# A change to a kernel

A Trainium2 kernel in Tile. Each change is traced through the code before it is run; then its result is given, and at the end why.

## The inputs

From the reference program:

~~~python
D_MODEL = 1024
BATCH = 1
SEQ = 512
DEPTH = 2
N_EVEN = (DEPTH + 1) // 2
N_ODD = DEPTH // 2
EPS = 1e-6
GLA_HEADS = 4
GLA_DK = 64
GLA_DV = 128
GLA_RANK = 16
GLA_TAU = 16.0
GLA_CHUNK = 64
GLA_QK = GLA_HEADS * GLA_DK
GLA_V = GLA_HEADS * GLA_DV
SWA_HEADS = 8
SWA_KV_HEADS = 2
SWA_HEAD_DIM = 64
SWA_GROUP = SWA_HEADS // SWA_KV_HEADS
WINDOW = 128
SWA_BLOCK = 128
SWA_Q = SWA_HEADS * SWA_HEAD_DIM
SWA_KV = SWA_KV_HEADS * SWA_HEAD_DIM
N_BUCKETS = 32
MAX_DISTANCE = 128
IN_SPLITS = (GLA_QK, GLA_QK, GLA_V, GLA_V, GLA_RANK, SWA_Q, SWA_KV, SWA_KV)
IN_COLS = GLA_QK + GLA_QK + GLA_V + GLA_V + GLA_RANK + SWA_Q + SWA_KV + SWA_KV
MIX_OUT = GLA_V + SWA_Q
POOL_WINDOWS = (2, 4, 8, 16)
POOL_GROUP = D_MODEL // 4
D_FF = 4 * D_MODEL
kernel_name = "hybrid_gla_swa_pool_adaln"
_drawn_inputs = setup_inputs
def setup_inputs(seed: int = 0) -> dict:
    key = jax.random.key(seed)
    ks = jax.random.split(key, 17)
    f32 = jnp.float32
    nrm = lambda k, s: jax.random.normal(k, s, f32)
    return {
        "x": nrm(ks[0], (BATCH, SEQ, D_MODEL)),
        "c": nrm(ks[1], (BATCH, D_MODEL)),
        "norm_w": 1.0 + 0.05 * nrm(ks[2], (DEPTH, 2, D_MODEL)),
        "ada_w": nrm(ks[3], (DEPTH, 2, D_MODEL, 3 * D_MODEL)) * (0.5 * D_MODEL ** -0.5),
        "ada_b": 0.01 * nrm(ks[4], (DEPTH, 2, 3 * D_MODEL)),
        "attn_w_in": nrm(ks[5], (N_EVEN, D_MODEL, IN_COLS)) * D_MODEL ** -0.5,
        "gla_w_gate": nrm(ks[6], (N_EVEN, GLA_RANK, GLA_QK)) * GLA_RANK ** -0.5,
        "gla_b_gate": 0.1 * nrm(ks[7], (N_EVEN, GLA_QK)),
        "gla_norm_w": 1.0 + 0.05 * nrm(ks[8], (N_EVEN, GLA_DV)),
        "attn_sinks": 0.5 * nrm(ks[9], (N_EVEN, SWA_HEADS)),
        "attn_w_out": nrm(ks[10], (N_EVEN, MIX_OUT, D_MODEL)) * MIX_OUT ** -0.5,
        "rel_bias": 0.5 * nrm(ks[11], (N_BUCKETS, SWA_HEADS)),
        "pool_w": nrm(ks[12], (N_ODD, 4, POOL_GROUP, POOL_GROUP)) * POOL_GROUP ** -0.5,
        "pool_scale": 1.0 + 0.1 * nrm(ks[13], (N_ODD, D_MODEL)),
        "mlp_w1": nrm(ks[14], (DEPTH, D_MODEL, D_FF)) * D_MODEL ** -0.5,
        "mlp_w2": nrm(ks[15], (DEPTH, D_FF, D_MODEL)) * D_FF ** -0.5,
        "final_norm_w": 1.0 + 0.05 * nrm(ks[16], (D_MODEL,)),
    }
def setup_inputs(seed=0):
    import zlib
    import numpy as np
    out = dict(_drawn_inputs(seed))
    spreads = {}
    factors = {'gla_b_gate': 7.136,
     'gla_norm_w': 7.063,
     'attn_sinks': 8.0,
     'rel_bias': 2.931,
     'pool_scale': 3.237}
    for name, (base, spread) in spreads.items():
        noise = np.random.default_rng([zlib.crc32(name.encode()), seed]).standard_normal(out[name].shape)
        drawn = base * np.exp(spread * noise) if base else spread * noise
        out[name] = __import__('jax').numpy.asarray(drawn.astype(out[name].dtype))
    for name, factor in factors.items():
        out[name] = (out[name] * factor).astype(out[name].dtype)
    return out
~~~

## The kernel

This version passes the check below. Parts that the changes do not touch are left out, as marked.

~~~python
import math
from contextlib import ExitStack
import numpy as np
import concourse.bass as bass
import concourse.tile as tile
from concourse import mybir
from concourse.masks import make_identity
from concourse._compat import with_exitstack
F32 = mybir.dt.float32
F32R = mybir.dt.float32r
I32 = mybir.dt.int32
AF = mybir.ActivationFunctionType
ALU = mybir.AluOpType
AX = mybir.AxisListType
P = 128
T = 512
D = 1024
ND = D // P
NT = T // P
FF = 4096
FC = 512
NFC = FF // FC
EPS = 1e-6
LR = 384
RAW = 1024
HALF = T // 2
# ... lines 27 to 43 left out
def _bands():
    bands = np.zeros((P, 4, HALF), np.float32)
# ... lines 46 to 54 left out
class _InOrder:
    def __init__(self, tc, engine):
        self.tc, self.engine = tc, engine
# ... lines 58 to 61 left out
def trunk(ctx: ExitStack, tc: tile.TileContext, ins, out):
    nc = tc.nc
    V, S, G, TE = nc.vector, nc.scalar, nc.gpsimd, nc.tensor
    PSUM = bass.MemoryType.PSUM
    const = ctx.enter_context(tc.tile_pool(name="const", bufs=1))
    xpool = ctx.enter_context(tc.tile_pool(name="xpool", bufs=1))
    h_a = ctx.enter_context(tc.tile_pool(name="h_a", bufs=1))
    wraw = ctx.enter_context(tc.tile_pool(name="wraw", bufs=4))
    wsplit = ctx.enter_context(tc.tile_pool(name="wsplit", bufs=4))
# ... lines 71 to 73 left out
    ps_tp = ctx.enter_context(tc.tile_pool(name="ps_tp", bufs=1, space=PSUM))
# ... lines 75 to 77 left out
    def nm(s):
        uid[0] += 1
        return f"{s}_{uid[0]}"
    def mm_ps():
        return ps_mm.tile([P, 512], F32, tag="mm", name=nm("mm"))
    def sc_ps():
        return ps_sc.tile([P, 512], F32, tag="sc", name=nm("sc"))
    def tp_ps():
        return ps_tp.tile([P, 512], F32, tag="tp", name=nm("tp"))
    def po_ps():
        return ps_po.tile([P, 512], F32, tag="po", name=nm("po"))
    def ad_ps():
        return ps_ad.tile([P, 512], F32, tag="ad", name=nm("ad"))
    def wk(tag, shape, dt=F32, bufs=None):
        kw = {} if bufs is None else {"bufs": bufs}
        return work.tile(list(shape), dt, tag=tag, name=nm(tag), **kw)
    HALVES = (slice(0, HALF), slice(HALF, T))
    Q = _InOrder(tc, nc.sync)
    c_sb = const.tile([P, ND], F32, name="c_sb")
    Q.dma_start(c_sb, ins["c"][0].rearrange("(p k) -> p k", p=P))
    first = ExitStack()
    fpool = first.enter_context(tc.tile_pool(name="first", bufs=1))
    big = lambda name: fpool.tile([P, D], F32, tag="big", name=nm(name), bufs=14)
    wv00 = ins["ada_w"][0, 0].rearrange("(p k) n -> p k n", p=P)
    def ada_loads(j0, nj):
        w = nj * P
        kt_ = 1024 // (2 * w)
        tiles = []
        for k0 in range(0, ND, kt_):
            rv = big("adaw").rearrange("p (s k n) -> p s k n", s=2, k=kt_)
            for s in range(2):
                c0 = 1024 * s + j0 * P
                Q.dma_start(rv[:, s], wv00[:, k0 : k0 + kt_, c0 : c0 + w])
            tiles.append(rv)
        return tiles
    ada_first = ada_loads(0, 1)
    xin = [big("xin") for tb in range(NT)]
    for tb in range(NT):
        Q.dma_start(xin[tb], ins["x"][0, P * tb : P * tb + P, :])
    ident = const.tile([P, P], F32, name="ident")
    make_identity(nc, ident)
    rows = wk("acc", (P, T))
    rows_b, rows_v = rows[:, 0:P], rows[0:11, P : 2 * P]
    nc.scalar.dma_start(rows_b[0:96], ins["ada_b"].rearrange("l s (j p) -> (l s j) p", p=P))
    nc.scalar.dma_start(rows_b[96:P], ins["norm_w"].rearrange("l s (j p) -> (l s j) p", p=P))
    G.dma_start(rows_v[0:8], ins["pool_scale"].rearrange("l (j p) -> (l j) p", p=P))
    G.dma_start(rows_v[8:9], ins["gla_norm_w"])
    G.dma_start(rows_v[9:11], ins["gla_b_gate"].rearrange("l (j p) -> (l j) p", p=P))
    inv_d = const.tile([P, P], F32, name="inv_d")
    G.memset(inv_d, 1.0 / D)
    inv_v = const.tile([P, P], F32, name="inv_v")
    G.memset(inv_v, 1.0 / P)
    one_col = const.tile([P, 63], F32, name="one_col")
    G.memset(one_col, 0.0)
    G.memset(one_col[:, 31:32], 1.0)
    eps = const.tile([P, 1], F32, name="eps")
    G.memset(eps, EPS)
    S.preload_act_table_set("natural_log_exp_and_others")
    sc = const.tile([P, ND], F32, name="sc")
    ec = const.tile([P, ND], F32, name="ec")
    S.activation(ec, c_sb, AF.Exp, scale=-1.0)
    V.tensor_scalar(ec, ec, 1.0, None, op0=ALU.add)
    V.reciprocal(ec, ec)
    V.tensor_tensor(sc, c_sb, ec, op=ALU.mult)
    cols_b = const.tile([P, 96], F32, name="cols_b")
    cols_n = const.tile([P, 32], F32, name="cols_n")
    tp = tp_ps()[:, 0:P]
    TE.transpose(tp, rows_b, ident)
    S.copy(cols_b, tp[:, 0:96])
    V.tensor_scalar(cols_n, tp[:, 96:P], -0.5, None, op0=ALU.mult)
    cols_v = const.tile([P, 11], F32, name="cols_v")
    tp = po_ps()
    TE.transpose(tp[:, 0:11], rows_v, ident[0:11, 0:11])
    S.copy(cols_v, tp[:, 0:11])
    V.tensor_scalar(cols_v[:, 8:9], cols_v[:, 8:9], -0.5, None, op0=ALU.mult)
    gnw = cols_v[:, 8:9]
    bgate = lambda j: cols_v[:, 9 + j : 10 + j]
    x = [xpool.tile([P, T], F32, name=f"x{j}") for j in range(ND)]
    sqsum = {}
    def add_square(j, hf, n_, fast=False):
        new, xj = (lambda: wk("acc", (P, T))[:, 0:HALF]) if fast else (lambda: wk("sq", (P, HALF))), x[j][:, HALVES[hf]]
        if n_ == 0:
            sqsum[hf] = [wk("sqsum", (P, HALF))]
        elif n_ == 1 and fast:
            sqsum[hf].append(pp.tile([P, HALF], F32, tag="sqsum2", name=nm("sqsum2")))
        i = n_ % len(sqsum[hf])
        if n_ < len(sqsum[hf]) and (n_ == 0 or fast):
            S.activation(sqsum[hf][i], xj, AF.Square)
        else:
            sq = new()
            S.activation(sq, xj, AF.Square)
            e = V if i == 1 or n_ == ND - 1 else G
            e.tensor_tensor(sqsum[hf][i], sqsum[hf][i], sq, op=ALU.add)
        if n_ == ND - 1 and fast:
            V.tensor_tensor(sqsum[hf][0], sqsum[hf][0], sqsum[hf][1], op=ALU.add)
    def rsqrt2(ms, y0, u):
        S.activation(y0, ms, AF.Ln, bias=eps)
        S.activation(y0, y0, AF.Exp, scale=-0.5)
        S.activation(u, y0, AF.Square)
# ... lines 177 to 186 stand in the diff
            mods[l, s] = (const.tile([P, 24], F32, name=f"mod{l}{s}"), const.tile([P, ND], F32, name=f"amul{l}{s}"))
    ada_rows = const.tile([P, P], F32, name="ada_rows")
    G.memset(ada_rows, 0.0)
    def ada_sum(accs, m_view, b_view, n):
        ada_bias(ada_cross(accs, n), m_view, b_view)
    def ada_bias(ps, m_view, b_view):
        if len(m_view.shape) == 3:
            ps = ps.rearrange("p (s j) -> p s j", s=2)
        V.tensor_tensor(m_view, ps, b_view, op=ALU.add)
    def ada_cross(accs, n):
        ps = ad_ps()[:, 0:n]
        for j in range(n):
            for i, acc in enumerate(accs):
                TE.matmul(ps[:, j : j + 1], acc(j), one_col[:, 31:32], start=i == 0, stop=i == len(accs) - 1)
        return ps
    def ada_acc(acc, rv, sk, first):
        if first:
            V.tensor_scalar(acc, rv, sk, None, op0=ALU.mult)
        else:
            V.scalar_tensor_tensor(acc, rv, sk, acc, op0=ALU.mult, op1=ALU.add)
    def ada_cols(l, s, c0, share=1):
        mod, am = mods[l, s]
        acc = wk("acc", (P, T))
        wv = ins["ada_w"][l, s].rearrange("(p k) n -> p k n", p=P)
        for k0 in range(0, ND, 2):
            rt = wraw.tile([P, RAW], F32, tag="raw", name=nm("adaw"))
            rv = rt.rearrange("p (k n) -> p k n", k=2)
            nc.sync.dma_start(rv, wv[:, k0 : k0 + 2, c0 : c0 + 512])
            if k0 < ND - 2 * share:
                for k in range(2):
                    ada_acc(acc, rv[:, k], sc[:, k0 + k : k0 + k + 1], k0 + k == 0)
            else:
                for k in range(2):
                    S.mul(rv[:, k], rv[:, k], sc[:, k0 + k : k0 + k + 1])
                G.tensor_tensor(rv[:, 0], rv[:, 0], rv[:, 1], op=ALU.add)
                G.tensor_tensor(acc, acc, rv[:, 0], op=ALU.add)
        n_, o = c0 // 512, 8 * (2 * l + s)
        r = o + n_
        ps = ad_ps()[:, 0:P]
        for j in range(4):
            TE.matmul(ps[32 * j : 32 * j + 32], one_col[:, 31 - r : 63 - r], acc[:, j * P : (j + 1) * P],
                      start=True, stop=True)
        V.tensor_tensor(ada_rows, ada_rows, ps, op=ALU.add)
        if n_ == 5 or n_ == 3 and l == 0:
            n0 = 4 if l == 0 and n_ == 5 else 0
            ps = ad_ps()[:, 0 : 4 * (n_ + 1 - n0)]
            TE.matmul(ps, ada_rows, ident.rearrange("p (j c) -> p c j", c=32)[:, o + n0 : r + 1], start=True, stop=True)
            b0 = (l * 2 + s) * 24
            V.tensor_tensor(mod[:, 4 * n0 : 4 * n_ + 4], ps, cols_b[:, b0 + 4 * n0 : b0 + 4 * n_ + 4], op=ALU.add)
            if n0 == 0:
                b0 = (l * 2 + s) * 8
                V.scalar_tensor_tensor(am, mod[:, 8:16], 1.0, cols_n[:, b0 : b0 + 8], op0=ALU.add, op1=ALU.mult)
# ... lines 239 to 252 stand in the diff
        n = a * b
        rt = wraw.tile([P, RAW], F32, tag="raw", name=nm("w"))
        if parts == 1:
            nc.sync.dma_start(rt[:, :n].rearrange("p (a b) -> p a b", a=a), src)
        else:
            dst = rt[:, :n].rearrange("p (a c b) -> p a c b", a=a, c=parts)
            for i in range(parts):
                nc.sync.dma_start(dst[:, :, i], src[:, :, i])
        pool = wsplit
        if spare:
            turn[0] += 1
            if turn[0] % 6 >= 4:
                pool = spare[0]
        th = pool.tile([P, RAW], F32R, tag="wh", name=nm("wh"))
        tl = pool.tile([P, RAW], F32R, tag="wl", name=nm("wl"))
        S.copy(th[:, :n], rt[:, :n])
        lo.tensor_tensor(tl[:, :n], rt[:, :n], th[:, :n].bitcast(F32), op=ALU.subtract)
        return (
            th[:, :n].rearrange("p (a b) -> p a b", a=a),
            tl[:, :n].rearrange("p (a b) -> p a b", a=a),
        )
    def mm3(ps, wh, wl, ah, al, start, stop):
        TE.matmul(ps, wh, ah, start=start, stop=False)
        TE.matmul(ps, wh, al, start=False, stop=False)
        TE.matmul(ps, wl, ah, start=False, stop=stop)
    def x_update(j, ps, g, ts=slice(0, T)):
        V.scalar_tensor_tensor(x[j][:, ts], ps, g, x[j][:, ts], op0=ALU.mult, op1=ALU.add)
    def down_halves(tiles, ah, al, g, ks, between, squares=True):
        for hf, ts in enumerate(HALVES):
            for j in range(ND):
                ps = mm_ps()[:, 0:HALF]
                cs = slice(j % 2 * P, (j % 2 + 1) * P)
                wh, wl = tiles[j // 2]
                for i in range(ks):
                    mm3(ps, wh[:, i, cs], wl[:, i, cs], ah(i)[:, ts], al(i)[:, ts], i == 0, i == ks - 1)
                x_update(j, ps, g[:, j : j + 1], ts)
                if squares:
                    add_square(j, hf, j)
                else:
                    between(hf, j)
            if squares:
                between(hf)
    w_in = ins["attn_w_in"][0].rearrange("(k p) n -> p k n", p=P)
    late = ExitStack()
    mod00, am00 = mods[0, 0]
    hh, hl = new_h(h_a)
    V, S, G, TE = [_InOrder(tc, e) for e in (V, S, G, TE)]
    def w_loads(j0, nj):
        tiles = []
        for j in range(j0, j0 + nj):
            rt = big("w")
            Q.dma_start(rt[:, 0:768], w_in[:, j, 1552:2320])
            tiles.append(rt)
        return tiles
    def w_hi(raws):
        his = []
        for rt in raws:
            th = wsplit.tile([P, RAW], F32R, tag="wh", name=nm("wh"))
            S.copy(th[:, 0:768], rt[:, 0:768])
            his.append(th)
        return his
    def w_lo(raws, his):
        los = []
        for rt, th in zip(raws, his):
            tl = wsplit.tile([P, RAW], F32R, tag="wl", name=nm("wl"))
            G.tensor_tensor(tl[:, 0:768], rt[:, 0:768], th[:, 0:768].bitcast(F32), op=ALU.subtract)
            los.append(tl)
        return los
    def ada_on_dve(rvs, ks, acc, first):
        kt_ = ND // len(rvs)
        for k in ks:
            ada_acc(acc, rvs[k // kt_][:, :, k % kt_], sc[:, k : k + 1], first and k == ks[0])
    def ada_on_act(rvs, acc):
        for k in range(2):
            S.mul(rvs[0][:, :, k], rvs[0][:, :, k], sc[:, k : k + 1])
        G.tensor_tensor(acc, rvs[0][:, :, 0], rvs[0][:, :, 1], op=ALU.add)
    def ada_psum(nj, acc):
        return ada_cross([lambda j: acc[:, j // nj, j % nj * P : (j % nj + 1) * P]], 2 * nj)
    def ada_mod(j0, nj, ps):
        some = lambda t: t.rearrange("p (s j) -> p s j", s=2)[:, :, j0 : j0 + nj]
        ada_bias(ps, some(mod00[:, 0:16]), some(cols_b[:, 0:16]))
        js = slice(j0, j0 + nj)
        V.scalar_tensor_tensor(am00[:, js], mod00[:, 8 + j0 : 8 + j0 + nj], 1.0, cols_n[:, js],
                               op0=ALU.add, op1=ALU.mult)
    new_acc = lambda nj: wk("acc", (P, T))[:, : 2 * nj * P].rearrange("p (s n) -> p s n", s=2)
    acc = new_acc(1)
    ada_on_dve(ada_first, range(ND), acc, True)
# ... lines 340 to 342 left out
    rs00 = sc_ps()
    tps = [f() for f in (sc_ps, tp_ps, po_ps, mm_ps, mm_ps, mm_ps)]
    def x_in(tb, js):
        for j in js:
            TE.transpose(tps[j][:, tb * P : (tb + 1) * P], xin[tb][:, j * P : (j + 1) * P], ident)
    def rs_bcast(tb):
        TE.matmul(rs00[:, tb * P : (tb + 1) * P], ss[:, tb : tb + 1].broadcast_to([P, P]), ident, start=True, stop=True)
    def x_copy(j, e):
        e(x[j], tps[j])
    def rms_of(t0, t1, between=None):
        s_, y_ = ss[:, t0:t1], sy[:, t0:t1]
        V.tensor_scalar(s_, s_, 1.0 / D, EPS, op0=ALU.mult, op1=ALU.add)
        S.activation(y_, s_, AF.Ln)
        S.activation(y_, y_, AF.Exp, scale=-0.5)
        if between:
            between()
        V.tensor_tensor(s_, s_, y_, op=ALU.mult)
        V.tensor_tensor(s_, s_, y_, op=ALU.mult)
        V.scalar_tensor_tensor(s_, s_, 3.0, y_, op0=ALU.subtract, op1=ALU.mult)
    for tb in range(NT):
# ... lines 363 to 365 left out
        S.activation(sqx, xin[tb], AF.Square, accum_out=ss[:, tb : tb + 1])
# ... lines 367 to 369 left out
    for tb in range(NT):
# ... lines 371 to 375 left out
    def x_scaled(j):
        xr[j] = fpool.tile([P, T], F32, tag="xr", name=nm("xr"), bufs=4)
        V.tensor_tensor(xr[j], x[j], rs00, op=ALU.mult)
    def h_parts(j):
        S.activation(hh[j], xr[j], AF.Identity, bias=mod00[:, j : j + 1], scale=am00[:, j : j + 1])
        S.activation(xr[j], xr[j], AF.Identity, bias=mod00[:, j : j + 1], scale=am00[:, j : j + 1])
    def h_lo(j):
        G.tensor_tensor(hl[j], xr[j], hh[j].bitcast(F32), op=ALU.subtract)
# ... lines 384 to 391 left out
    def qkv(i, k_):
        j0, nj = stages[i]
        his, los = parts[i]
        for j in range(j0, j0 + nj):
            w, a = ((his, hh), (los, hh), (his, hl))[k_]
            for c in range(6):
                TE.matmul(qkv_ps[c], w[j - j0][:, c * P : (c + 1) * P], a[j], start=j == 0 and k_ == 0,
                          stop=j == ND - 1 and k_ == 2)
# ... lines 400 to 409 left out
        for tb in range(NT):
# ... lines 411 to 414 left out
    for i, (j0, nj) in enumerate(stages):
        js = range(j0, j0 + nj)
# ... lines 417 to 452 left out
    V, S, G, TE = nc.vector, nc.scalar, nc.gpsimd, nc.tensor
    first.close()
    with ExitStack() as st:
        gp_ = st.enter_context(tc.tile_pool(name="gla", bufs=1))
        gw = st.enter_context(tc.tile_pool(name="gla_w", bufs=2))
        swa_stack = ExitStack()
        sp = swa_stack.enter_context(tc.tile_pool(name="swa", bufs=1, side="right"))
# ... lines 460 to 475 left out
        G.affine_select(out=caus, in_=caus, compare_op=ALU.is_ge, fill=0.0, base=0,
                        pattern=[[0, 2], [1, P]], channel_multiplier=-1)
# ... lines 478 to 484 left out
        bias = [sp.tile([P, 4, 256], F32, name=f"bias{i}") for i in range(2)]
# ... lines 486 to 509 left out
        tp = tp_ps()
        for tb in range(NT):
# ... lines 512 to 515 left out
        def swa(n, kv):
            lo = 0 if n else 128
# ... lines 518 to 557 left out
        def proj(tiles, c0, m=P):
            ps = mm_ps()
            for k in range(ND):
                wh, wl, kk = tiles[k]
                mm3(ps[0:m], wh[:, kk, c0 : c0 + m], wl[:, kk, c0 : c0 + m], hh[k], hl[k], k == 0, k == ND - 1)
            return ps
        def load_cols(c0, n, per):
            by = []
            for k0 in range(0, ND, per):
                wh, wl = load_w(w_in[:, k0 : k0 + per, c0 : c0 + n], per, n, lo=G)
                by += [(wh, wl, i) for i in range(per)]
            return by
        def load_w_pair(i):
            by = []
            for k0 in (0, 4):
                src = w_in[:, k0 : k0 + 4, 0:512].rearrange("p k (b n) -> p k b n", b=2)
                wh, wl = load_w(src[:, :, :, i * P : (i + 1) * P], 4, 256, 2, lo=G)
# ... lines 575 to 583 left out
        def gates():
# ... lines 585 to 588 left out
            for i in range(2):
# ... lines 590 to 598 left out
                for c in range(8):
                    cs = slice(64 * c, 64 * c + 64)
# ... lines 601 to 613 left out
        def k_end(i):
            e = gw.tile([P, T], F32, tag="ga", name=nm("ke"))
            V.tensor_tensor(e.rearrange("p (n c) -> p n c", c=64), kt[i].rearrange("p (n c) -> p n c", c=64),
                            dec[i].unsqueeze(2).broadcast_to([P, 8, 64]), op=ALU.mult)
            tp = mm_ps()
            for tb in range(NT):
                TE.transpose(tp[:, tb * P : (tb + 1) * P], e[:, tb * P : (tb + 1) * P], ident)
            S.copy(kn[:, :, i * P : (i + 1) * P], tp.rearrange("p (a b) -> p a b", a=NT))
        def v_block(half, tbs):
            if tbs[0] == 0:
                wt["v"] = load_cols(512 + 256 * half, 256, 4)
            ps2 = mm_ps()
            for n_, tb in enumerate(tbs):
                ps = ps2[:, 256 * n_ : 256 * n_ + 256]
                for k in range(ND):
                    wh, wl, kk = wt["v"][k]
                    ah, al = hh[k][:, tb * P : (tb + 1) * P], hl[k][:, tb * P : (tb + 1) * P]
                    TE.matmul(ps, ah, wh[:, kk], start=k == 0, stop=False)
                    TE.matmul(ps, ah, wl[:, kk], start=False, stop=False)
                    TE.matmul(ps, al, wh[:, kk], start=False, stop=k == ND - 1)
# ... lines 634 to 659 left out
        h_b = ctx.enter_context(tc.tile_pool(name="h_b", bufs=1, side="right"))
# ... lines 661 to 667 left out
        oh, ol = new_h(h_a)
        carry = [None]
        def gla_intra(tb):
            ts_ = slice(tb * P, (tb + 1) * P)
            aT = lw.tile([P, 4, P], F32, tag="aT", name=nm("aT"))
            G.memset(aT, 0.0)
            for o in range(2):
                ps = sc_ps().rearrange("p (h i) -> p h i", h=4)
                for i in range(2):
                    TE.matmul(ps[:, i], kt[i][rows2[o], ts_], qt[i][rows2[o], ts_], start=True, stop=True)
                V.copy_predicated(aT[:, 2 * o : 2 * o + 2], caus.bitcast(I32), ps[:, 0:2])
            return aT
        def gla_state(tb):
            state = carry[0]
            states = [state]
            for cc in range(2):
# ... lines 684 to 687 left out
                pd = tp_ps()
                for h in range(4):
                    TE.matmul(pd[rows2[h % 2], (h // 2) * P : (h // 2 + 1) * P],
                                     kn[tk, tb, h * 64 : h * 64 + 64], gv[tb][tk, h * P : (h + 1) * P],
                                     start=True, stop=True)
                new = gw.tile([P, 256], F32, tag="state", name=nm("state"), bufs=4)
                if state is None:
                    V.tensor_copy(new, pd[:, 0:256])
                else:
                    for i in range(2):
                        V.scalar_tensor_tensor(new[:, i * P : (i + 1) * P], state[:, i * P : (i + 1) * P],
                                               dec[i][:, c : c + 1], pd[:, i * P : (i + 1) * P],
                                               op0=ALU.mult, op1=ALU.add)
                state = new
                states.append(state)
            carry[0] = state
            return [(cc, states[cc]) for cc in range(2) if states[cc] is not None]
        def gla_out(tb, aT, inter):
            ts_ = slice(tb * P, (tb + 1) * P)
            on = lw.tile([P, T], F32, tag="on", name=nm("on"))
            sq = gw.tile([P, T], F32, tag="ga", name=nm("osq"))
            for o in range(2):
                po = po_ps()[:, 0:256]
                for i in range(2):
                    h = 2 * i + o
                    TE.matmul(po[:, i * P : (i + 1) * P], gv[tb][:, h * P : (h + 1) * P], aT[:, 2 * o + i],
                                     start=True, stop=not inter)
                    for n_, (cc, s_) in enumerate(inter):
                        TE.matmul(po[:, i * P + 64 * cc : i * P + 64 * cc + 64],
                                         s_[rows2[o], i * P : (i + 1) * P],
                                         qt[i][rows2[o], tb * P + 64 * cc : tb * P + 64 * cc + 64],
                                         start=False, stop=n_ == len(inter) - 1)
                cs = slice(256 * o, 256 * o + 256)
                S.activation(sq[:, cs], po, AF.Square)
                S.mul(on[:, cs], po, gnw)
            pm = sc_ps()
            TE.matmul(pm, inv_v, sq, start=True, stop=True)
            rs = rsqrt2(pm, gw.tile([P, T], F32, tag="gm", name=nm("gy")), gw.tile([P, T], F32, tag="ga", name=nm("gu")))
            V.tensor_tensor(on, on, rs, op=ALU.mult)
            on4 = on.rearrange("p (h t) -> p h t", h=4)
            V.tensor_tensor(on4, on4, gg[:, :, ts_], op=ALU.mult)
            for o in range(2):
                for i in range(2):
                    h, cs = 2 * i + o, slice((2 * o + i) * P, (2 * o + i + 1) * P)
                    S.copy(oh[h][:, ts_], on[:, cs])
                    V.tensor_tensor(ol[h][:, ts_], on[:, cs], oh[h][:, ts_].bitcast(F32), op=ALU.subtract)
        w_out = ins["attn_w_out"][0].rearrange("(k p) n -> p k n", p=P)
        def swa_out(jp):
            wh, wl = load_w(w_out[:, 4:8, jp * 256 : jp * 256 + 256], 4, 256, lo=G)
            for j in (2 * jp, 2 * jp + 1):
                ps = mm_ps()
                cs = slice(j % 2 * P, (j % 2 + 1) * P)
                for i in range(4):
                    mm3(ps, wh[:, i, cs], wl[:, i, cs], oh[4 + i], ol[4 + i], i == 0, i == 3)
                x_update(j, ps, mod00[:, 16 + j : 17 + j])
# ... lines 743 to 746 left out
        for i in range(4):
            S.copy(oh[4 + i], osw[i])
            G.tensor_tensor(ol[4 + i], osw[i], oh[4 + i].bitcast(F32), op=ALU.subtract)
        for tb in range(NT):
            nxt = (gla_intra(tb + 1), gla_state(tb + 1)) if tb + 1 < NT else None
            with tc.issue_after(log_exp.ins):
                gla_out(tb, aT, inter)
            if nxt:
                aT, inter = nxt
            swa_out(tb)
            ada_cols(0, 1, 1024 + 512 * tb)
        tiles = [load_w(w_out[:, 0:4, jp * 256 : jp * 256 + 256], 4, 256) for jp in range(4)]
        h = new_h(h_b)
        def h_half(hf):
            rs = rstd(hf)
            for j in range(ND):
                make_h(0, 1, h, j, HALVES[hf], rs)
        down_halves(tiles, lambda i: oh[i], lambda i: ol[i], mod00[:, 16:24], 4, h_half)
# ... lines 765 to 864 stand in the diff
        if c <= 6:
            ada_cols(1, 0, 512 * (c - 1))
            ada_cols(1, 1, 512 * (c - 1))
    pool_stack = ExitStack()
    pp = pool_stack.enter_context(tc.tile_pool(name="poolm", bufs=1))
    gs = const.tile([P, ND], F32, name="gs")
    mod10, am10 = mods[1, 0]
    band_h = pp.tile([P, 4, HALF], F32R, name="band_h")
    first_h = pp.tile([P, 4, PAD], F32R, name="first_h")
    first_l = pp.tile([P, 4, PAD], F32R, name="first_l")
# ... lines 875 to 882 stand in the diff
        rt = wraw.tile([P, RAW], F32, tag="raw", name=nm("band"))
        rv = rt.rearrange("p (g n) -> p g n", g=4)
        nc.sync.dma_start(rv, ins["bands"])
        S.copy(band_h, rv)
        rt = wraw.tile([P, RAW], F32, tag="raw", name=nm("band"))
        rv = rt[:, 0 : 4 * PAD].rearrange("p (g n) -> p g n", g=4)
        nc.sync.dma_start(rv, ins["band_starts"])
        S.copy(first_h, rv)
        V.tensor_tensor(first_l, rv, first_h.bitcast(F32), op=ALU.subtract)
        V.tensor_tensor(gs, mod10[:, 16:24], cols_v[:, 0:8], op=ALU.mult)
        S.copy(shift_h, mod10[:, 0:8])
        V.tensor_tensor(shift_l, mod10[:, 0:8], shift_h.bitcast(F32), op=ALU.subtract)
        pw = ins["pool_w"][0].rearrange("g (k p) n -> p (g k) n", p=P)
        for g in range(4):
            if g % 2 == 0:
                rt = wraw.tile([P, RAW], F32, tag="raw", name=nm("pw"))
                nc.sync.dma_start(rt.rearrange("p (a b) -> p a b", a=4), pw[:, 2 * g : 2 * g + 4])
                ps = sc_ps()
            rv = rt[:, g % 2 * T : (g % 2 + 1) * T]
            wh, wl = h_tile(4 + g, True, "pwh"), h_tile(4 + g, False, "pwl")
            S.copy(wh, rv)
            V.tensor_tensor(wl, rv, wh.bitcast(F32), op=ALU.subtract)
            o = ps[:, g % 2 * 256 : (g % 2 + 1) * 256]
            for k in range(2):
                j = 2 * g + k
                pw_h[j], pw_l[j] = [t_[:, 256 * k : 256 * k + 256] for t_ in (wh, wl)]
                for i, (sh, w) in enumerate(((shift_h, pw_h), (shift_h, pw_l), (shift_l, pw_h))):
# ... lines 910 to 946 stand in the diff
        if hf:
            for u in (u_h, u_l):
                mms.append((ps[:, 0:PAD], u[b0 - 1, g][:, cs], band_h[:, g, P : P + PAD]))
        else:
            for u, r in ((u_h, first_h), (u_h, first_l), (u_l, first_h)):
                mms.append((ps[:, 0:PAD], u[0, g][:, cs], r[:, g]))
        for u in (u_h, u_l):
# ... lines 954 to 978 stand in the diff
    ss = fp.tile([P, 24], F32, name="ss", bufs=1)
    outs = {}
    def finish(hf, j):
        for tb in (2 * hf, 2 * hf + 1):
            if j % 4 == 0:
                outs[tb, j // 4] = sc_ps() if j < 4 else (tp_ps if tb % 2 else po_ps)()
            TE.transpose(outs[tb, j // 4][:, j % 4 * P : (j % 4 + 1) * P], x[j][:, tb * P : (tb + 1) * P], ident)
            if j in (3, 6, 7):
                c, c0, c1 = {3: (0, 0, 512), 6: (1, 0, 384), 7: (2, 384, 512)}[j]
                S.activation(wk("acc", (P, T))[:, c0:c1], outs[tb, j // 4][:, c0:c1], AF.Square,
                             accum_out=ss[:, 4 * tb + c : 4 * tb + c + 1])
            if j == ND - 1:
                r, y = ss[:, 16 + tb : 17 + tb], ss[:, 20 + tb : 21 + tb]
                V.reduce_sum(r, ss[:, 4 * tb : 4 * tb + 3], axis=AX.X)
                V.tensor_scalar(r, r, 1.0 / D, EPS, op0=ALU.mult, op1=ALU.add)
                S.activation(y, r, AF.Ln)
                S.activation(y, y, AF.Exp, scale=-0.5)
                V.scalar_tensor_tensor(r, r, y, y, op0=ALU.mult, op1=ALU.mult)
                V.tensor_scalar(r, r, -0.5, 1.5, op0=ALU.mult, op1=ALU.add)
                V.tensor_tensor(r, r, y, op=ALU.mult)
                o = wraw.tile([P, RAW], F32, tag="raw", name=nm("o"))
                for q in range(2):
# ... lines 1001 to 1007 stand in the diff
    import concourse.bacc as bacc
    from concourse.bass_utils import run_bass_kernel_spmd
    nc = bacc.Bacc("TRN2", target_bir_lowering=False, num_devices=1)
    given = {name: np.ascontiguousarray(inputs[name]) for name in _INS}
    given["bucket_rows"] = _bucket_rows()
    given["bands"], given["band_starts"] = _bands()
    arrays, aps = {}, {}
    for name, a in given.items():
        arrays[f"in_{name}"] = a
        aps[name] = nc.dram_tensor(f"in_{name}", a.shape, mybir.dt.from_np(a.dtype), kind="ExternalInput").ap()
# ... lines 1018 to 1022 left out
~~~

## The check

Each version is built for the chip and then run in the instruction-level simulator with its race detector on. The run must end, and the outputs must be finite and agree with the reference within bounds. A version can fail by a data race, a semaphore race, a deadlock, NaN or inf, wrong values, a read of memory that it has not written, or a refusal by the build. The simulator fills memory that was never written with NaN and refuses most reads of bytes that still belong to an earlier tile. Tile gives a tile its slot at its first write; tiles of one tag take their slots in the order in which the code first writes them, while other ready work may be reordered; a deadlock over slots is found when the kernel is built.

## Change 1, to the kernel above

~~~diff
--- before.py
+++ after.py
@@ -177,10 +177,14 @@
         V.scalar_tensor_tensor(u, ms, EPS, u, op0=ALU.add, op1=ALU.mult)
         V.scalar_tensor_tensor(u, u, 3.0, y0, op0=ALU.subtract, op1=ALU.mult)
         return u
-    def rstd(hf):
-        ps = ad_ps()[:, 0:HALF]
-        TE.matmul(ps, inv_d, sqsum[hf][0], start=True, stop=True)
-        return rsqrt2(ps, wk("rs_y", (P, HALF)), wk("rs_u", (P, HALF)))
+    def rstd(hf, cols=HALF):
+        ps = ad_ps()[:, 0:cols]
+        if cols == HALF:
+            TE.matmul(ps, inv_d, sqsum[hf][0], start=True, stop=True)
+        else:
+            for b in range(cols):
+                TE.matmul(ps[:, b : b + 1], sqsum[hf][0][:, b * P : (b + 1) * P], inv_d[:, 0:1], start=True, stop=True)
+        return rsqrt2(ps, wk("rs_y", (P, HALF))[:, 0:cols], wk("rs_u", (P, HALF))[:, 0:cols])
     mods = {}
     for l in range(2):
         for s in range(2):
@@ -239,14 +243,19 @@
     def new_h(pool):
         return ([pool.tile([P, T], F32R, tag=f"hh{j}", name=nm("hh")) for j in range(ND)],
                 [pool.tile([P, T], F32R, tag=f"hl{j}", name=nm("hl")) for j in range(ND)])
-    def make_h(l, s, h, j, ts, rs):
+    def make_h(l, s, h, j, ts, rs, mix=False):
         mod, am = mods[l, s]
-        hh, hl = h
         t = wk("ht", (P, HALF))
-        V.scalar_tensor_tensor(t, x[j][:, ts], am[:, j : j + 1], rs, op0=ALU.mult, op1=ALU.mult)
-        S.activation(hh[j][:, ts], t, AF.Identity, bias=mod[:, j : j + 1])
-        V.scalar_tensor_tensor(hl[j][:, ts], t, mod[:, j : j + 1], hh[j][:, ts].bitcast(F32),
-                               op0=ALU.add, op1=ALU.subtract)
+        hj, lj, shift, scale = h[0][j][:, ts], h[1][j][:, ts], mod[:, j : j + 1], am[:, j : j + 1]
+        if mix and j % 2:
+            V.tensor_tensor(t, x[j][:, ts], rs, op=ALU.mult)
+            S.activation(hj, t, AF.Identity, bias=shift, scale=scale)
+            S.activation(t, t, AF.Identity, bias=shift, scale=scale)
+            G.tensor_tensor(lj, t, hj.bitcast(F32), op=ALU.subtract)
+        else:
+            V.scalar_tensor_tensor(t, x[j][:, ts], scale, rs, op0=ALU.mult, op1=ALU.mult)
+            S.activation(hj, t, AF.Identity, bias=shift)
+            V.scalar_tensor_tensor(lj, t, shift, hj.bitcast(F32), op0=ALU.add, op1=ALU.subtract)
     spare = []
     turn = [0]
     def load_w(src, a, b, parts=1, lo=V):
@@ -765,100 +774,74 @@
         late.close()
     gp = ctx.enter_context(tc.tile_pool(name="mlp", bufs=2))
     spare.append(ctx.enter_context(tc.tile_pool(name="wsplit2", bufs=2)))
-    def mlp(l, h, after, filler, squares=True):
-        hh, hl = h
-        gate = mods[l, 1][0][:, 16:24]
-        w1 = ins["mlp_w1"][l].rearrange("(k p) f -> p k f", p=P)
-        w2 = ins["mlp_w2"][l].rearrange("(f p) d -> p f d", p=P)
-        def act(gh, gl, f, ts, ps):
+    class Mlp:
+        def __init__(self, l, h):
+            self.h, self.gate = h, mods[l, 1][0][:, 16:24]
+            self.w1 = ins["mlp_w1"][l].rearrange("(k p) f -> p k f", p=P)
+            self.w2 = ins["mlp_w2"][l].rearrange("(f p) d -> p f d", p=P)
+        def new_g(self):
+            return (gp.tile([P, 4, T], F32R, tag="gh", name=nm("gh")), gp.tile([P, 4, T], F32R, tag="gl", name=nm("gl")))
+        def act(self, g, f, ts, ps):
+            gh, gl = g
             r = gp.tile([P, T], F32, tag="r", name=nm("r"))[:, 0 : ts.stop - ts.start]
             S.activation(r, ps, AF.Relu)
             S.activation(gh[:, f, ts], r, AF.Square)
             V.tensor_tensor(r, r, r, op=ALU.mult)
             V.tensor_tensor(gl[:, f, ts], r, gh[:, f, ts].bitcast(F32), op=ALU.subtract)
-        def new_g():
-            return (gp.tile([P, 4, T], F32R, tag="gh", name=nm("gh")), gp.tile([P, 4, T], F32R, tag="gl", name=nm("gl")))
-        def up_first():
-            gs = [new_g(), new_g()]
-            tiles = {(fp, k0): load_w(w1[:, k0 : k0 + 4, 256 * fp : 256 * fp + 256], 4, 256, lo=V)
-                     for fp in range(3) for k0 in (0, 4)}
-            def mm_up(ps, f, k, ts):
-                wh, wl = tiles[f // 2, k // 4 * 4]
-                cs = slice(f % 2 * P, (f % 2 + 1) * P)
-                mm3(ps, wh[:, k % 4, cs], wl[:, k % 4, cs], hh[k][:, ts], hl[k][:, ts], k == 0, k == ND - 1)
-            for ts in HALVES:
-                new = (tp_ps, po_ps) if l == 0 else (mm_ps, mm_ps)
-                banks = [e() for e in new]
-                view = lambda f: banks[f % 2][:, f // 2 % 2 * HALF : (f // 2 % 2 + 1) * HALF]
+        def load_first(self, lo):
+            self.gs = [self.new_g(), self.new_g()]
+            self.first = {(fp, k0): load_w(self.w1[:, k0 : k0 + 4, 256 * fp : 256 * fp + 256], 4, 256, lo=lo)
+                          for fp in range(3) for k0 in (0, 4)}
+        def up_part(self, ps, f, k, ts):
+            (hh, hl), (wh, wl) = self.h, self.first[f // 2, k // 4 * 4]
+            cs = slice(f % 2 * P, (f % 2 + 1) * P)
+            mm3(ps, wh[:, k % 4, cs], wl[:, k % 4, cs], hh[k][:, ts], hl[k][:, ts], k == 0, k == ND - 1)
+        def up_half(self, hf, wide, banks):
+            ts = HALVES[hf]
+            for fs in [range(wide)] + [[f] for f in range(wide, 6)]:
+                pss = [banks()[:, 0:HALF] for f in fs]
                 for k in range(ND):
-                    for f in range(2):
-                        mm_up(view(f), f, k, ts)
-                for f in range(2):
-                    act(*gs[0], f, ts, view(f))
-                for f in range(2, 6):
-                    if f == 4 or f == 5 and l == 0:
-                        banks[f % 2] = new[f % 2]()
-                    elif f == 5:
-                        view = lambda f: banks[0][:, HALF:T]
-                    for k in range(ND):
-                        mm_up(view(f), f, k, ts)
-                    act(*gs[f // 4], f % 4, ts, view(f))
-            return gs
-        def up(c, g=None):
-            gh, gl = g or new_g()
-            for f in range(2 if g else 0, 4):
+                    for ps, f in zip(pss, fs):
+                        self.up_part(ps, f, k, ts)
+                for ps, f in zip(pss, fs):
+                    self.act(self.gs[f // 4], f % 4, ts, ps)
+        def up(self, c, g=None):
+            hh, hl = self.h
+            f0 = 2 if g else 0
+            g = g or self.new_g()
+            for f in range(f0, 4):
                 if f % 2 == 0:
                     by = []
                     for k0 in (0, 4):
                         c0 = c * FC + f * P
-                        wh, wl = load_w(w1[:, k0 : k0 + 4, c0 : c0 + 256], 4, 256)
+                        wh, wl = load_w(self.w1[:, k0 : k0 + 4, c0 : c0 + 256], 4, 256)
                         by += [(wh, wl, i) for i in range(4)]
                 ps = mm_ps()
                 cs = slice(f % 2 * P, (f % 2 + 1) * P)
                 for k in range(ND):
                     wh, wl, kk = by[k]
                     mm3(ps, wh[:, kk, cs], wl[:, kk, cs], hh[k], hl[k], k == 0, k == ND - 1)
-                act(gh, gl, f, slice(0, T), ps)
-            return gh, gl
-        def down(c, gh, gl):
+                self.act(g, f, slice(0, T), ps)
+            return g
+        def down(self, c, g):
+            gh, gl = g
             for j in range(ND):
                 if j % 2 == 0:
-                    wh, wl = load_w(w2[:, 4 * c : 4 * c + 4, j * P : j * P + 256], 4, 256)
+                    wh, wl = load_w(self.w2[:, 4 * c : 4 * c + 4, j * P : j * P + 256], 4, 256)
                 ps = mm_ps()
                 cs = slice(j % 2 * P, (j % 2 + 1) * P)
                 for f in range(4):
                     mm3(ps, wh[:, f, cs], wl[:, f, cs], gh[:, f], gl[:, f], f == 0, f == 3)
-                x_update(j, ps, gate[:, j : j + 1])
-        def down_last(gs):
-            tiles = {}
-            for hf, js in enumerate((range(ND), (2, 3, 4, 5, 6, 7, 0, 1))):
-                ts = HALVES[hf]
-                for n_, j in enumerate(js):
-                    if hf == 0 or j < 2:
-                        tiles[j] = load_w(w2[:, 24:32, j * P : (j + 1) * P], 8, P, lo=G)
-                    wh, wl = tiles[j]
-                    ps = mm_ps()[:, 0:HALF]
-                    for f in range(8):
-                        gh, gl = gs[f // 4]
-                        mm3(ps, wh[:, f], wl[:, f], gh[:, f % 4, ts], gl[:, f % 4, ts], f == 0, f == 7)
-                    x_update(j, ps, gate[:, j : j + 1], ts)
-                    add_square(j, hf, n_)
-                    after[0](hf, j)
-                after[1](hf)
-        prev, g1 = up_first()
-        for c in range(1, NFC):
-            g = up(c, g1 if c == 1 else None)
-            if c < NFC - 1 or not squares:
-                down(c - 1, *prev)
-            filler(c)
-            gs, prev = (prev, g), g
-        if squares:
-            down_last(gs)
-            return
-        c = NFC - 1
-        tiles = [load_w(w2[:, 4 * c : 4 * c + 4, jp * 256 : jp * 256 + 256], 4, 256) for jp in range(4)]
-        gh, gl = prev
-        down_halves(tiles, lambda i: gh[:, i], lambda i: gl[:, i], gate, 4, after, squares)
+                x_update(j, ps, self.gate[:, j : j + 1])
+        def middle(self, last, filler):
+            gs = self.gs
+            for c in range(1, NFC):
+                g = self.up(c, gs[1] if c == 1 else None)
+                if c > 1:
+                    gs.append(g)
+                if c - 1 < last:
+                    self.down(c - 1, gs[c - 1])
+                filler(c)
     def filler0(c):
         if c == 7:
             pool_load()
@@ -875,8 +858,11 @@
     shift_w = pp.tile([P, 4, 256], F32, name="shift_w")
     shift_h = pp.tile([P, ND], F32R, name="shift_h")
     shift_l = pp.tile([P, ND], F32R, name="shift_l")
-    pw_h, pw_l, u_h, u_l, u_ps, h1 = {}, {}, {}, {}, {}, []
-    bank4 = lambda g: (sc_ps, sc_ps, tp_ps, po_ps)[g]()
+    pw_h, pw_l, u_h, u_l, u_parts, u_ps = {}, {}, {}, {}, {}, {}
+    four = [0]
+    def bank4():
+        four[0] += 1
+        return (sc_ps, sc_ps, tp_ps, po_ps)[(four[0] - 1) % 4]()
     def h_tile(i, hi, name):
         return h_a.tile([P, T], F32R, tag=f"{'hh' if hi else 'hl'}{i}", name=nm(name))
     def pool_load():
@@ -910,37 +896,35 @@
                     TE.matmul(o, sh[:, j : j + 1].broadcast_to([P, P]), w[j], start=k + i == 0, stop=k + i == 3)
             if g % 2:
                 S.copy(shift_w[:, g - 1 : g + 1].rearrange("p g n -> p (g n)"), ps)
-    def pool_in(hf, j):
-        if not h1:
-            h1.append(new_h(h_b))
-        ts, g, am = HALVES[hf], j // 2, am10[:, j : j + 1]
-        part = lambda lo, j_: h1[0][lo][j_][:, HALVES[1]]
-        S.mul(part(0, j), x[j][:, ts], am)
-        V.scalar_tensor_tensor(part(1, j), x[j][:, ts], am, part(0, j).bitcast(F32), op0=ALU.mult, op1=ALU.subtract)
-        if j % 2 == 0:
-            return
-        ps = u_ps[hf, g] = bank4(g if hf == 0 else (g - 1) % 4)
+    part = lambda lo, j: h1[lo][j][:, HALVES[1]]
+    def pool_a(hf, j):
+        V.scalar_tensor_tensor(part(1, j), x[j][:, HALVES[hf]], am10[:, j : j + 1], part(0, j).bitcast(F32),
+                               op0=ALU.mult, op1=ALU.subtract)
+    def pool_in(hf, g):
+        ps = u_ps[hf, g] = bank4()
         for b in range(2):
             tb, o = slice(b * P, (b + 1) * P), ps[:, 256 * b : 256 * b + 256]
-            for j_ in (j - 1, j):
-                a_h, a_l = part(0, j_)[:, tb], part(1, j_)[:, tb]
-                TE.matmul(o, a_h, pw_h[j_], start=j_ < j, stop=False)
-                TE.matmul(o, a_h, pw_l[j_], start=False, stop=False)
-                TE.matmul(o, a_l, pw_h[j_], start=False, stop=j_ == j)
-    def pool_scale_u(hf, g, rs):
-        ps = u_ps[hf, g]
+            for j in (2 * g, 2 * g + 1):
+                a_h, a_l = part(0, j)[:, tb], part(1, j)[:, tb]
+                TE.matmul(o, a_h, pw_h[j], start=j % 2 == 0, stop=False)
+                TE.matmul(o, a_h, pw_l[j], start=False, stop=False)
+                TE.matmul(o, a_l, pw_h[j], start=False, stop=j % 2 == 1)
+    def pool_scale_u(hf, g):
+        ps, rs = u_ps[hf, g], rs_u[hf]
         th, tl = h_tile(4 * hf + g, True, "uh"), h_tile(4 * hf + g, False, "ul")
         for b in range(2):
             o = ps[:, 256 * b : 256 * b + 256]
             V.scalar_tensor_tensor(o, o, rs[:, b : b + 1], shift_w[:, g], op0=ALU.mult, op1=ALU.add)
+            u_h[2 * hf + b, g], u_l[2 * hf + b, g] = [t_[:, 256 * b : 256 * b + 256] for t_ in (th, tl)]
         S.copy(th, ps)
-        V.tensor_tensor(tl, ps, th.bitcast(F32), op=ALU.subtract)
-        for b in range(2):
-            u_h[2 * hf + b, g], u_l[2 * hf + b, g] = [t_[:, 256 * b : 256 * b + 256] for t_ in (th, tl)]
-    def pool_out(hf, n, ps):
+        u_parts[hf, g] = th, tl
+    def pool_lo_u(hf, g):
+        th, tl = u_parts[hf, g]
+        V.tensor_tensor(tl, u_ps[hf, g], th.bitcast(F32), op=ALU.subtract)
+    def pool_out(hf, n):
         g, b0 = n // 2, 2 * hf
         cs = slice(n % 2 * P, (n % 2 + 1) * P)
-        ps = ps[:, n % 2 * HALF : (n % 2 + 1) * HALF]
+        ps = out_ps[hf, n] = bank4()[:, 0:HALF]
         mms = []
         for u in (u_h, u_l):
             mms.append((ps, u[b0, g][:, cs], band_h[:, g]))
@@ -954,25 +938,72 @@
             mms.append((ps[:, P:HALF], u[b0 + 1, g][:, cs], band_h[:, g, 0:P]))
         for i, (o, lhs, rhs) in enumerate(mms):
             TE.matmul(o, lhs, rhs, start=i == 0, stop=i == len(mms) - 1)
-        x_update(n, ps, gs[:, n : n + 1], HALVES[hf])
-    def pool_mix(hf):
-        gr = (0, 1, 2, 3) if hf == 0 else (1, 2, 3, 0)
-        ps = ad_ps()[:, 0:2]
-        for b in range(2):
-            TE.matmul(ps[:, b : b + 1], sqsum[hf][0][:, b * P : (b + 1) * P], inv_d[:, 0:1], start=True, stop=True)
-        rs = rsqrt2(ps, wk("rs_y", (P, HALF))[:, 0:2], wk("rs_u", (P, HALF))[:, 0:2])
-        for g in gr:
-            pool_scale_u(hf, g, rs)
-        for i, g in enumerate(gr):
-            ps = bank4(i)
-            for n in (2 * g, 2 * g + 1):
-                pool_out(hf, n, ps)
-                add_square(n, hf, 2 * i + n % 2, True)
-        rs = rstd(hf)
-        for j in range(ND):
-            make_h(1, 1, h1[0], j, HALVES[hf], rs)
-    mlp(0, h, (pool_in, pool_mix), filler0)
+    mlp0 = Mlp(0, h)
+    mlp0.load_first(V)
+    alternate = [0]
+    def tp_po():
+        alternate[0] += 1
+        return (po_ps, tp_ps)[alternate[0] % 2]()
+    for hf in range(2):
+        mlp0.up_half(hf, 2, tp_po)
+    mlp0.middle(6, filler0)
+    h1 = new_h(h_b)
+    mlp1 = Mlp(1, h1)
+    out_ps, rs_u, rs_h, down_ps, up_ps, counts = {}, {}, {}, {}, {}, {}
+    turn[0] = -1
+    tiles, again = [[load_w(mlp0.w2[:, 24:32, j * P : (j + 1) * P], 8, P, lo=G) for j in js] for js in (range(ND), range(2))]
+    mlp1.load_first(G)
+    def nth(*key):
+        counts[key] = counts.get(key, -1) + 1
+        return counts[key]
+    def s_down(hf, j, part):
+        ts, (wh, wl) = HALVES[hf], (again if hf and j < 2 else tiles)[j]
+        if part != "b":
+            down_ps[hf, j] = mm_ps()[:, 0:HALF]
+        for f in {"": range(8), "a": range(4), "b": range(4, 8)}[part]:
+            gh, gl = mlp0.gs[6 + f // 4]
+            mm3(down_ps[hf, j], wh[:, f], wl[:, f], gh[:, f % 4, ts], gl[:, f % 4, ts], f == 0, f == 7)
+    def s_x(hf, j, _):
+        x_update(j, down_ps[hf, j], mlp0.gate[:, j : j + 1], HALVES[hf])
+        add_square(j, hf, nth("x", hf))
+        S.mul(part(0, j), x[j][:, HALVES[hf]], am10[:, j : j + 1])
+    def s_y(hf, n, _):
+        x_update(n, out_ps[hf, n], gs[:, n : n + 1], HALVES[hf])
+        add_square(n, hf, nth("y", hf), True)
+    def s_r(hf, *_):
+        rs_u[hf] = rstd(hf, 2)
+    def s_R(hf, *_):
+        rs_h[hf] = rstd(hf)
+    def s_f(hf, f, part):
+        if part != "b":
+            up_ps[hf, f] = mm_ps()[:, 0:HALF]
+        for k in {"": range(8), "a": range(4), "b": range(4, 8)}[part]:
+            mlp1.up_part(up_ps[hf, f], f, k, HALVES[hf])
+    steps = {
+        "d": s_down, "x": s_x, "y": s_y, "r": s_r, "R": s_R, "f": s_f,
+        "a": lambda hf, j, _: pool_a(hf, j),
+        "u": lambda hf, g, _: pool_in(hf, g),
+        "s": lambda hf, g, _: pool_scale_u(hf, g),
+        "t": lambda hf, g, _: pool_lo_u(hf, g),
+        "b": lambda hf, n, _: pool_out(hf, n),
+        "h": lambda hf, j, _: make_h(1, 1, h1, j, HALVES[hf], rs_h[hf], True),
+        "g": lambda hf, f, _: mlp1.act(mlp1.gs[f // 4], f % 4, HALVES[hf], up_ps[hf, f]),
+    }
+    E = mybir.EngineType
+    with tc.manual_schedule(engines={E.PE, E.DVE, E.Activation}):
+        for step in ("dA0 xA0 aA0 dA1 xA1 aA1 dA2 xA2 aA2 uA0 dA3 xA3 aA3 dA4 xA4 aA4 uA1 dA5 xA5 aA5 dA6 xA6 aA6 uA2 "
+            "dA7 xA7 aA7 dB2 rA uA3 "
+            "sA0 sA1 tA0 dB3 xB2 sA2 tA1 bA0 sA3 tA2 yA0 aB2 dB4a tA3 "
+            "bA2 bA1 xB3 yA2 yA1 dB4b aB3 bA4 bA3 yA4 yA3 dB5a xB4 bA6 bA5 yA6 yA5 aB4 dB5b bA7 yA7 uB1 "
+            "xB5 dB6 RA aB5 dB7 xB6 aB6 hA0 hA1 hA2 uB2 dB0 xB7 aB7 hA3 hA4 hA5 uB3 dB1 xB0 aB0 hA6 hA7 "
+            "xB1 aB1 fA0 rB uB0 fA1 gA0 "
+            "sB1 sB2 tB1 bB2 sB3 tB2 yB2 fA2a gA1 "
+            "bB4 bB3 sB0 yB4 yB3 tB3 fA2b tB0 bB6 bB5 yB6 yB5 fA3a gA2 bB0 bB7 yB0 yB7 fA3b bB1 yB1 "
+            "fA4 gA3 RB fA5 gA4 hB0 hB1 hB2 hB3 gA5 hB4 hB5 hB6 hB7 "
+        ).split():
+            steps[step[0]]("AB".index(step[1]), int(step[2:3] or 0), step[3:])
     pool_stack.close()
+    mlp1.up_half(1, 3, mm_ps)
     fp = ctx.enter_context(tc.tile_pool(name="fin", bufs=2))
     fwb = fp.tile([P, D], F32, name="fwb", bufs=1)
     nc.sync.dma_start(fwb, ins["final_norm_w"].partition_broadcast(P))
@@ -1001,7 +1032,10 @@
                     qs = slice(q * T, (q + 1) * T)
                     V.scalar_tensor_tensor(o[:, qs], outs[tb, q], r, fwb[:, qs], op0=ALU.mult, op1=ALU.mult)
                     nc.sync.dma_start(out[0, tb * P : (tb + 1) * P, qs], o[:, qs])
-    mlp(1, h1[0], finish, lambda c: None, squares=False)
+    mlp1.middle(7, lambda c: None)
+    tiles = [load_w(mlp1.w2[:, 28:32, jp * 256 : jp * 256 + 256], 4, 256) for jp in range(4)]
+    gh, gl = mlp1.gs[7]
+    down_halves(tiles, lambda i: gh[:, i], lambda i: gl[:, i], mlp1.gate, 4, finish, False)
 _INS = ["x", "c", "norm_w", "ada_w", "ada_b", "attn_w_in", "gla_w_gate", "gla_b_gate", "gla_norm_w",
         "attn_sinks", "attn_w_out", "rel_bias", "pool_w", "pool_scale", "mlp_w1", "mlp_w2", "final_norm_w"]
 def kernel(**inputs):
~~~

### Trace

1. Diff in order.
 - `rstd(hf, cols)`: ad bank, 2 columns or HALF; tags rs_y, rs_u.
 - `make_h(..., mix)`: odd j uses V, two S activations and a G subtract; tag ht.
 - `mlp` becomes class `Mlp`: tags gh, gl, r; `load_first`, `up_half`, `middle`.
 - `bank4()` now rotates sc, sc, tp, po by a counter.
 - `pool_in` is split into S.mul in `s_x`, `pool_a` and `pool_in`; `pool_scale_u` is split, with `pool_lo_u` reading the u bank later; `pool_out` takes its own bank per n.
 - The driver: 10 down tiles plus 6 first-up tiles loaded up front, then a step string under `tc.manual_schedule(engines={E.PE, E.DVE, E.Activation})`.
 - Tail: `mlp1.up_half(1, 3, mm_ps)`, `middle(7, ...)`, `down_halves`.

2. `rstd` with cols 2: out [128,1], stationary sqsum 128 columns, moving inv_d[:, 0:1]; b = 0, 1 cover 256 columns. The same matmuls stood in the removed `pool_mix`. Operands are legal; one bank of ad.

3. `make_h` mix, odd j: t = x·rs; hj = t·scale + shift; t is then rewritten in place with the same affine; G subtracts hj from t. Both G inputs and lj are SBUF, so the ban on GpSimd in PSUM is not touched. The values match the even branch.

4. `Mlp.middle(6, filler0)`: gs starts [g0, g1]. c=1: `up(1, gs[1])` fills f 2,3, then down(0). c=2 appends gs[2], then down(1). c=7 appends gs[7]; 6 < 6 is false, so gs[6] and gs[7] stay for `s_down`, which takes `mlp0.gs[6 + f // 4]`. gh has bufs=2: does `mlp1.load_first` need a third? Its `new_g` only names tiles; the first write is gA0, after dB1, the last read of gs[6], gs[7]. The slots are free by then.

5. Weight slots: `turn[0] = -1`, so turns 0..15. wsplit (4) gets j0,j1,j2,j3,j6,j7,again0,again1, then four first-up tiles (fp1, fp2); wsplit2 (2) gets j4,j5, then two (fp0). j6 needs j0 out, after dA0; j7 after dA1; again0 after dB2; again1 after dB3; fp0 after dB4b and dB5b; fp1 after dB6, dB7; fp2 after dB0, dB1. Each precedes its first use in the string (dB0 is after dB3, fA0 after dB5b, fA2 after dB7, fA4 after dB1). The load copies lie outside the block and may be interleaved with it. No cycle in the weights.

6. mm slots: the pool's lines are left out, but `tps` holds three mm banks at once, so at least 3. Allocations against releases: dB2, dB3, xB2, dB4a, xB3, dB5a, xB4, ... dB6, dB7, xB6, dB0, xB7, dB1, xB0, xB1, fA0, fA1, gA0, fA2a, gA1, fA3a, gA2, fA4, gA3, fA5. Never more than two are live. Closed.

7. Scratch `part(lo, j)` is the second half of h1: uA_g reads it, then xB_j rewrites it. uA3 is before xB2 in the string and the overlap is tracked. uB1 follows aB3, uB2 follows aB5, uB3 follows aB7, uB0 follows aB1. hB writes that half after uB0. Bytes are written before each read.

8. sqsum: xB2 opens the xB sum before yA0 opens the yA one, so two are live together, where the removed code had them one after another. Does "sqsum" have two slots? The `work` pool line is left out, so this stays undecided. sqsum2 (pp, bufs=1) is taken by yA's second term and freed by the closing V add at yA7, before yB.

9. Rotating banks. Counter n, bank (sc, sc, tp, po)[n % 4]; printed: `ps_tp ... bufs=1`. Calls for A: uA0=0 sc, uA1=1 sc, uA2=2 tp, uA3=3 po, bA0=4 sc, bA2=5 sc, bA1=6 tp, bA4=7 po, bA3=8 sc, bA6=9 sc, bA5=10 tp, bA7=11 po.
 Last reader of a u bank is `pool_lo_u` (step t): `V.tensor_tensor(tl, u_ps[hf, g], ...)`. Last reader of a b bank is its y step.
 bA1 (tp) needs tA2: the string has "sA3 tA2 yA0 aB2 dB4a tA3 bA2 bA1", so tA2 is earlier. bA4 (po) needs tA3: earlier. bA5 (tp) needs yA1: earlier. bA7 (po) needs yA4: earlier. Half A closes.

10. Half B: uB1=12 sc, uB2=13 sc, uB3=14 tp, uB0=15 po, bB2=16 sc, bB4=17 sc, bB3=18 tp, bB6=19 po, bB5=20 sc, bB0=21 sc, bB7=22 tp, bB1=23 po.
 uB3 (tp) after bA5: yA5 is earlier. uB0 (po) after bA7: yA7 is earlier. bB2 (sc) after tB1, bB4 (sc) after tB2: both earlier.
 bB3 is 18, 18 % 4 = 2, tp. The previous tp tile is u_ps[B, 3], whose last reader is tB3. The string reads "bB4 bB3 sB0 yB4 yB3 tB3": tB3 comes after bB3.

11. Does another order save it? The bB3 matmuls on PE need tp's only slot, which is freed by tB3, a DVE instruction. DVE in the string's order meets sB0, yB4, yB3, then tB3. yB3 is `x_update(n, out_ps[hf, n], ...)`, which reads the bank bB3 writes. So bB3 waits for tB3, tB3 is behind yB3, and yB3 waits for bB3. The block pins DVE and PE by name in `manual_schedule`, and the Trainium skill gives VectorE a strict FIFO queue, so tB3 cannot pass yB3 at run time. Only a builder that hoisted tB3 despite the manual schedule would break the loop.

12. The recount: no other `bank4` caller exists (`pool_load` calls sc_ps directly), and the counter is 0 at uA0. uB order in the text is uB1, uB2, uB3, uB0. The number 18 stands. For comparison bB6 (po) needs tB0, and "tB0 bB6" has it in order, so the string elsewhere places each t before the reuse of its bank.

13. Remaining: bB6 and bB7 read u_l[.., 3], written at tB3, before them. h_tile(4+g) for uB reuses the pw_h[g] slot, free after uB_g. rs_y/rs_u: rA ends at sA3 before RA; RA ends at hA7 before rB; rB ends at sB0 before RB. `step[2:3] or 0` handles "rA" and "RB". All of these close.

14. Weighing: the cycle bB3 → tB3 → yB3 → bB3 over the single tp slot holds on every order that respects the block; the sqsum count is only possible trouble, and of the same kind. No value or memory fault was found ahead of it. Forecast: a deadlock over the tp slot, found when the kernel is built.

Verdict before the run: it deadlocks (chance of passing: 5 in 100).

### Result

The version deadlocked.

~~~text
DeadlockException: Deadlock detected!
Tile wh_1088_6731 (needed by I-6733, InstTensorCopy from kernel.py::277) is waiting for a slot of tag 'wh' of pool 'wsplit2' (bufs=2); all of that tag's slots are held by wh_930_5387, wh_933_5393.
Tile wh_1098_6803 (needed by I-6805, InstTensorCopy from kernel.py::277) is waiting for a slot of tag 'wh' of pool 'wsplit' (bufs=4); all of that tag's slots are held by wh_936_5399, wh_939_5405, wh_942_5411, wh_945_5417.
Tile w_1107_6869 (needed by I-6870, InstDMACopy from kernel.py::265) is waiting for a slot of tag 'raw' of pool 'wraw' (bufs=4); all of that tag's slots are held by w_1087_6729, w_1090_6735, w_1097_6801, w_1102_6835.
Tile tp_1042_6312 (needed by I-6313, InstMatmult from kernel.py::940) is waiting for a slot of tag 'tp' of pool 'ps_tp' (bufs=1); all of that tag's slots are held by tp_1018_6123.
If the tiles on a line above must be live at the same time, raise bufs= for their tag or give some of them another tag.
  line 1053, in kernel: with tile.TileContext(nc, schedule_with_timeline_sim=True) as tc:
~~~

## Trying a fix

Steps 10 and 11 found it: `tp_1042_6312`, needed by the matmul at line 940, is bB3's bank, and the slot holder `tp_1018_6123` is `u_ps[B, 3]`, kept for tB3. The repair must put tB3 before bB3, as tA3 precedes bA1. The `wh` and `raw` lines follow.

~~~diff
--- before.py
+++ after.py
@@ -999,5 +999,5 @@
             "xB1 aB1 fA0 rB uB0 fA1 gA0 "
             "sB1 sB2 tB1 bB2 sB3 tB2 yB2 fA2a gA1 "
-            "bB4 bB3 sB0 yB4 yB3 tB3 fA2b tB0 bB6 bB5 yB6 yB5 fA3a gA2 bB0 bB7 yB0 yB7 fA3b bB1 yB1 "
+            "tB3 bB4 bB3 sB0 yB4 yB3 fA2b tB0 bB6 bB5 yB6 yB5 fA3a gA2 bB0 bB7 yB0 yB7 fA3b bB1 yB1 "
             "fA4 gA3 RB fA5 gA4 hB0 hB1 hB2 hB3 gA5 hB4 hB5 hB6 hB7 "
         ).split():
~~~

tB3 needs only uB3's bank and sB3's copy, both earlier, so it frees tp before bB3 without waiting for yB3. Later bank reuses, bB6 after tB0, bB5 after yB2, bB0 after yB4, bB7 after yB3 and bB1 after yB6, stay in order. No tile is added. The stalled point lies past xB2 and yA0, so `sqsum` likely has its two slots. A fault hidden in the tail is the remaining risk. Chance of passing: 91 in 100.

The patched version passed the check.

The run confirms that the moved tB3 clears the deadlock and that no second fault lay behind it in the simulator; the patched version was not run on a chip. The patch cures the fault. tB3 now also precedes sB0 and yB4 on VectorE, while bB4 on TensorE gains no wait; directly before bB3 would serve too. The forecast's "needs only" leaves out the slot of `tl`, which is free after uB3. Its pattern "as tA3 precedes bA1" is true of the string but names the wrong pair: in half A the tp bank of bA1 is freed by tA2, while tA3 frees the po bank of bA4. Its "must" is also too strict: what breaks the cycle is that tB3 stands ahead of yB3 on VectorE, and writing tB3 before bB3 is one way to get that.

## Why change 1 failed

A tile's last reader must not stand, on an engine whose order is kept, behind an instruction that waits for the tile that takes its slot. Here `ps_tp` has `bufs=1`, so that tile is the next one of the tag, and `manual_schedule` keeps the written order of the engines it lists. Before the change `pool_scale_u` held both the scaling and the subtract, and `pool_mix` ran it for all four groups before any `pool_out`, so every u bank had its last reader first.

On a chip. The build stops while the instructions are being ordered, so no program exists and nothing reaches a chip.

The trace in hindsight. Steps 10 and 11 decided it and hold, and the recount of calls 0 to 23 agrees, as do the two live mm banks and the weight turns 0 to 15.

One slip: step 13 says uB "reuses the pw_h[g] slot". `pw_h` is keyed by j, so the tile of `h_tile(4 + g)` held `pw_h[2g]` and `pw_h[2g+1]`; the order, free after uB_g, still stands.

Step 8 left the sqsum slots open because the `work` pool line is left out; the patched version keeps that code and passes, so the doubt is settled there. Step 9's "Half A closes" lists only tp and po reuses, and the sc pool's line is left out; the pass covers sc as well. Step 11 assumed that `manual_schedule` keeps the written order, which the message bears out.

To carry over. When a hand-written step order is pinned on several engines and banks rotate through the slots of a tag, number every allocation, find the tile that takes over each slot, and check that no pinned engine has the old tile's last reader behind an instruction that waits, directly or through other engines, for the new tile.
